# A change to a kernel

A Trainium2 kernel in raw Bass. Each change is traced through the code before it is run; then its result is given, and at the end why.

## The inputs

From the reference program:

~~~python
D_MODEL = 1024
BATCH = 1
SEQ = 256
DEPTH = 2
N_MIXERS = 2
HEAD_DIM = 64
N_HEADS = D_MODEL // HEAD_DIM
N_RWKV = (DEPTH + 1) // 2
N_MOBA = DEPTH // 2
DECAY_LORA = max(32, int(round(1.8 * D_MODEL ** 0.5 / 32)) * 32)
AAA_LORA = max(32, int(round(1.8 * D_MODEL ** 0.5 / 32)) * 32)
GATE_LORA = max(32, int(round(0.6 * D_MODEL ** 0.8 / 32)) * 32)
GN_EPS = HEAD_DIM * 1e-5
MOBA_BLOCK = 256
MOBA_TOPK = 3
Q_CHUNK = 128
ROPE_THETA = 10000.0
D_FF = -(-8 * D_MODEL // (3 * 256)) * 256
ALPHA = (2 * DEPTH) ** 0.25
BETA = (8 * DEPTH) ** -0.25
LN_EPS = 1e-5
DEPTH_2 = 4
N_MIXERS_2 = 3
N_A_LAYERS = (DEPTH_2 + 2) // 3
N_B_LAYERS = (DEPTH_2 + 1) // 3
N_C_LAYERS = DEPTH_2 // 3
RMS_EPS = 1e-6
CONV_W = 3
NA_HEAD_DIM = 64
NA_HEADS = D_MODEL // NA_HEAD_DIM
GRID_W = 64
NA_MAX_ROWS = 8
NA_COLS = 16
NA_QCOLS = 16
NA_SPAN = NA_QCOLS + NA_COLS
HYENA_ORDER = 2
HYENA_BANDS = 16
HYENA_EMB = 1 + 2 * HYENA_BANDS
HYENA_FILTER_HIDDEN = 64
HYENA_DECAY_TARGET = 1e-2
def setup_inputs(seed=0):
    out = dict(first_inputs(seed))
    for name, value in second_inputs(seed + 1).items():
        if name != "x":
            out[name + "_2"] = value
    return out
def setup_inputs(seed=0):
    import zlib
    import numpy as np
    out = dict(_drawn_inputs(seed))
    spreads = {}
    factors = {'rwkv_w1': 3.936,
     'rwkv_w2': 3.85,
     'rwkv_a0': 2.766,
     'rwkv_k_k': 3.86,
     'rwkv_gn_b': 5.739,
     'b_q_norm_g_2': 8.0,
     'b_k_norm_g_2': 8.0,
     'b_rpb_2': 36.557,
     'c_short_b_2': 6.875,
     'c_f_b1_2': 8.0,
     'c_f_b2_2': 8.0,
     'c_f_freq_2': 8.0}
    for name, (base, spread) in spreads.items():
        noise = np.random.default_rng([zlib.crc32(name.encode()), seed]).standard_normal(out[name].shape)
        drawn = base * np.exp(spread * noise) if base else spread * noise
        out[name] = __import__('jax').numpy.asarray(drawn.astype(out[name].dtype))
    for name, factor in factors.items():
        out[name] = (out[name] * factor).astype(out[name].dtype)
    return out
~~~

## The kernel

This version passes the check below. Parts that the changes do not touch are left out, as marked.

~~~python
from contextlib import ExitStack, contextmanager
import numpy as np
import concourse.bass as bass
from concourse import mybir
F32 = mybir.dt.float32
F32R = mybir.dt.float32r
BF16 = mybir.dt.bfloat16
U32 = mybir.dt.uint32
ALU = mybir.AluOpType
ACT = mybir.ActivationFunctionType
AX_X = mybir.AxisListType.X
P = 128
SEQ, D = 256, 1024
TT, KT = SEQ // P, D // P
HEADS, HD = 16, 64
# ... lines 16 to 26 left out
CH = 64
STEPS = (2, 4, 8, 16, 32)
UNITS = 2 * TT
# ... lines 30 to 42 left out
LAYERS = ("rwkv", "ffn", "moba", "ffn", "conv", "ffn", "near", "ffn", "hyena", "ffn", "conv", "ffn")
# ... lines 44 to 56 left out
        before = dict(self.count)
# ... lines 58 to 65 left out
def program(nc, A, out, layers=LAYERS):
# ... lines 67 to 72 left out
    def scope(*tensors):
        with ExitStack() as s:
            return [s.enter_context(nc.sbuf_tensor(n, shape, (dtype or [F32])[0])) for n, shape, *dtype in tensors]
# ... lines 76 to 79 left out
    [ART] = scope(("ar_turned", [P, 2, KT, SEQ]))
    [RHS] = scope(("rhs_rw", [P, TT, 2, KT, HD]))
    ah, al = keep("operand_hi", [P, KT, SEQ], F32R), keep("operand_lo", [P, KT, SEQ], F32R)
    tok = keep("token_scratch", [P, TT, D])
# ... lines 84 to 90 stand in the diff
    stat = keep("stat", [P, 64])
    mom = keep("moments", [P, TT, 2])
    rstd = keep("rstd", [P, 32])
    acc = ctx.enter_context(nc.psum_tensor("acc", [P, 4, 512], F32))
    aux = ctx.enter_context(nc.psum_tensor("aux", [P, 4, 512], F32))
    with ExitStack() as s:
        def rwkv(name, shape, dtype=F32):
            return s.enter_context(nc.sbuf_tensor(name, shape, dtype))
        [TM] = scope(("t_rw", [P, TT, 2, KT, CH]))
        [YF] = scope(("y_rw", [P, TT, D]))
        R, K, V = rwkv("r_rw", [P, TT, D]), rwkv("k_rw", [P, TT, D]), rwkv("v_rw", [P, TT, D])
        IC = rwkv("iclr_rw", [P, TT, D])
        KK = rwkv("kk_rw", [P, TT, D])
        DEC, TMP = scope(("decay_rw", [P, TT, D]), ("tmp_rw", [P, TT, D]))
        AKRK = rwkv("akrk_rw", [P, TT, 2, KT, 2, CH])
        VEC, L1, L2, LW, LA, MU = scope(
# ... lines 107 to 114 stand in the diff
        BTT = rwkv("b_turned", [P, KT, SEQ])
        [FM] = scope(("transition_rw", [P, 2, KT, HD]))
        KTT = rwkv("k_turned", [P, KT, SEQ])
        G2 = rwkv("g2_rw", [P, D])
        G2b = rwkv("g2b_rw", [GLORA - P, D])
        SG, SGb = rwkv("sg_rw", [P, SEQ]), rwkv("sgb_rw", [GLORA - P, SEQ])
        DCOL = rwkv("decay_col", [P, KT, 3])
        KEEP = rwkv("keep_masks", [P, 2, CH])
        I64 = rwkv("ident_64", [P, CH])
# ... lines 124 to 130 stand in the diff
    MIX = [TMP[:].rearrange("p t (k n) -> p (t k) n", n=SEQ), KK[:].rearrange("p t (k n) -> p (t k) n", n=SEQ)]
    HH, HL, SILU, HM, FIRSTG = scope(
        ("hidden_hi", [P, FK, SEQ], F32R), ("hidden_lo", [P, FK, SEQ], F32R),
        ("silu_ff", [P, 2, TT, 256]), ("hidden_ff", [P, 2, TT, 256]), ("first_rms_gain", [P, D]))
    with ExitStack() as s:
# ... lines 136 to 145 left out
        [BIAS] = scope(("bias_at", [P, HEADS, BIAS_W]))
        [BIASL] = scope(("bias_lo", [P, HEADS, BIAS_W], F32R))
    OH, OL, CT, ZT, CV, YT = scope(
        ("conv_hi", [P, KT, SEQ], F32R), ("conv_lo", [P, KT, SEQ], F32R), ("c_conv", [P, KT, SEQ]),
        ("z_conv", [P, KT, SEQ]), ("conv_out", [P, KT, SEQ]), ("y_conv", [P, KT, SEQ]))
    HV, HX1, HX2, HF, EO2, FR, WIN, SKIP, STAGE, DFT, DFTP, DTMP, IDFT, EMBT, FW, FW3, TAPS3, FCOL, H1, ARG, ONES, COL, SGN, NCOL = scope(
# ... lines 152 to 161 left out
    HCV = tok[:].rearrange("p b (k n) -> p b k n", n=SEQ)
# ... lines 163 to 165 left out
    w_used = [sem(f"w_used{s}") for s in range(SLOTS)]
    m = {n: sem(n) for n in (
        "x_in", "x2_in", "rwkv_in", "vec_in", "gn_in", "consts_in", "res_in", "ln_in", "moba_in", "causal_in", "near_in", "bias_in", "bias_masked", "bias_hi_ready", "ident_r_set", "hyena_in", "rev2_in", "fw3_built",
        "halves_set", "presets", "ones_set", "identb_set", "causal_set", "bias_ready",
# ... lines 170 to 178 stand in the diff
        "silu_ready", "hidden_ready", "hidden_turned", "hidden_hi", "hidden_lo", "hidden_last",
        "in_done", "qk_square", "qk_summed", "qk_done", "qk_turned", "qk_copied", "scores_ready", "max_ready", "probs_ready", "probs_normed",
        "probs_turned", "probs_copied_a", "probs_copied_v", "o_ready",
        "c_done", "z_done", "y_done", "conv_hi_done", "conv_lo_done",
# ... lines 183 to 194 left out
    def ps(b):
        return acc[:, b, :] if b < 4 else aux[:, b - 4, :]
    def heads_of(b):
        return ps(b).rearrange("p (k n) -> p k n", k=KT)
    def half_of(s):
        return slice(s * CH, (s + 1) * CH)
    def chunk(t, s):
        return slice(t * P + s * CH, t * P + (s + 1) * CH)
    def head(e, kt):
        return slice((2 * kt + e) * HD, (2 * kt + e + 1) * HD)
    def nth(q, at=None):
        n = q // SLOTS + 1
        return n if at is None else at[0] * (at[1] // SLOTS) + n
# ... lines 208 to 235 left out
    def _(pe):
        due = Tally(pe)
# ... lines 238 to 246 left out
        def block_tokens(q, pair, at=None, operand_half=None, after={}):
            for i in range(4):
                if operand_half and i % 2 == 0:
                    operand_half()
                pe.wait_ge(w_lo[(q + i) % SLOTS], nth(q + i, at))
# ... lines 252 to 256 left out
        def keep_busy(n, bank=7):
            for _ in range(n):
                pe.matmul(ps(bank), ident[:], ident[:].unsqueeze(1).to_broadcast([P, 4, P]), start=True, stop=True)
        def first_block(q, src, turn_after, after):
            keep_busy({"moba": 5, "near": 3}.get(after, 0))
            turn(src, 0)
            keep_busy({"rwkv": 3, "ffn": 0 if src is tok else 3, "moba": 3, "near": 1}.get(after, 0))
# ... lines 264 to 274 left out
        def block_channels(q, pair, operand_waits=False, after={}):
            for i in range(4):
# ... lines 277 to 280 left out
                for kk in range(2):
                    kt = 2 * i + kk
                    for c in range(4):
                        for x, w in PE_PASSES:
                            mm = pe.matmul(acc[:, 2 * pair + c // 2, (c % 2) * SEQ:(c % 2 + 1) * SEQ],
                                           W[w][:, s, kk * 512 + c * P:kk * 512 + (c + 1) * P], (ah, al)[x][:, kt, :],
                                           start=(kt == 0 and c % 2 == 0 and (x, w) == (0, 0)),
                                           stop=(kt == KT - 1 and c % 2 == 1 and (x, w) == (1, 0)), skip_group_check=True)
# ... lines 289 to 291 left out
        def project(q, tiles, hi, lo, before, first=0):
# ... lines 293 to 322 left out
        def rwkv(q):
# ... lines 324 to 385 left out
            for t in range(TT):
                for n, src in enumerate((IC, R, K, KK)):
# ... lines 388 to 393 left out
                        pe.wait_ge(m["rkv_done"], due(m["rkv_done"]))
                    for kt in range(KT):
                        mm = pe.transpose(ps(2 * n + kt // 4)[:, (kt % 4) * P:(kt % 4 + 1) * P], src[:, t, kt * P:(kt + 1) * P], ident[:])
                    mm.then_inc(m["rows_turned"], 1)
# ... lines 398 to 407 stand in the diff
                for kt in range(4 * x, 4 * x + 4):
                    for e, s in ((0, 0), (1, 1), (0, 1), (1, 0)):
                        of, at = half_of(e), chunk(t, s)
                        mm = pe.matmul(ps(b + e)[half_of(s), (kt % 4) * P:(kt % 4 + 1) * P], src[of, kt, at], ART[of, :, kt, at],
                                       start=True, stop=True, skip_group_check=True)
                mm.then_inc(m["rb_ready"] if src is BTT else m["akrk_ready"], 1)
            freed()
            by_own_rows(0, 0)
            freed()
            by_both_rows(2, 0, 0, BTT)
# ... lines 418 to 432 stand in the diff
                for kt in range(KT):
                    for s in range(2):
                        mm = pe.matmul(ps(b)[half_of(s), kt * CH:(kt + 1) * CH], left(half_of(s), t, e, kt), right(half_of(s), t, e, kt),
                                       start=(start and kt == 0), stop=(stop and kt == KT - 1), skip_group_check=True)
                return mm
            matrix = lambda x: lambda of, t, e, kt: x[of, t, e, kt, :]
            tokens = lambda x: lambda of, t, e, kt: x[of, t, head(e, kt)]
# ... lines 440 to 454 stand in the diff
                        mm = pe.matmul(ps(b)[half_of(s), cols], INV[half_of(1 - s), t, e, kt, :], TM[half_of(1 - s), t, e, kt, :],
                                       start=(kt == 0), stop=(kt == KT - 1), skip_group_check=True)
                    if not final:
                        for s in range(2):
                            mm = pe.matmul(ps(b + 1)[half_of(1 - s), cols], TM[half_of(1 - s), t, e, kt, :], INV[half_of(1 - s), t, e, kt, :],
                                           start=(kt == 0), stop=(kt == KT - 1), skip_group_check=True)
                mm.then_inc(m["e_ready"], 1)
# ... lines 462 to 468 stand in the diff
                pe.matmul(ps(6 * t + c), SGb[:, t * P:(t + 1) * P], G2b[:, cs], start=False, stop=True).then_inc(m["gate_ready"], 1)
            def keys_by_values(t):
                if t == 0:
                    pe.wait_ge(m["akrk_copied"], due(m["akrk_copied"]))
                    pe.wait_ge(m["v_centred"], due(m["v_centred"]))
# ... lines 474 to 506 stand in the diff
                                 start=(start and kt == 0), stop=(stop and kt == KT - 1), skip_group_check=True)
            def two_chunks(c, b, left, right, start=True, stop=True):
                for kt in range(KT):
# ... lines 510 to 514 left out
            def by_values(t, b):
                for left, right, first in ((by_key(1), tokens(V), True), (matrix(RBT), matrix(U0), False)):
                    for e in range(2):
                        mm = by_chunks(2 * t + e, b + e, left, right, start=first, stop=False)
                return mm
            def next_state(c):
                for kt in range(KT):
                    for e in range(2):
                        of = half_of(e)
                        mm = pe.matmul(ps(states[c])[of, kt * HD:(kt + 1) * HD], FM[of, c - 1, kt, :], ST[of, c - 1, kt, :], start=False,
                                       stop=(kt == KT - 1), skip_group_check=True)
                mm.then_inc(m["fs_ready"], 1)
            def by_state(c):
                t, s = c // 2, c % 2
                for kt in range(KT):
                    for e in range(2):
                        of = half_of(e)
                        mm = pe.matmul(ps((4, 2)[t] + e)[half_of(s), kt * HD:(kt + 1) * HD], ART[of, 1, kt, chunk(t, s)], ST[of, c - 1, kt, :],
# ... lines 533 to 543 stand in the diff
            by_values(0, 4).then_inc(m["y_started"], 1)
            pe.wait_ge(m["s_ready"], due(m["s_ready"]))
            pe.wait_ge(m["f_copied"], due(m["f_copied"], 2))
            next_state(1)
# ... lines 548 to 551 left out
            for left, right, first in ((tokens(K), tokens(V), True), (tokens(IC), matrix(U0), False)):
# ... lines 553 to 556 left out
            for kt in range(KT):
                for e in range(2):
                    mm = to_channels(3, 7, matrix(WM), matrix(RBT), e, kt, True, True)
# ... lines 560 to 583 left out
        def taps(f, a, c, b):
# ... lines 585 to 588 left out
            for x in range(2):
                of = half_of(x)
                mm = pe.matmul(aux[:, b + x, :], H1[of, a * P:(a + 1) * P], FW3[of, f, cols_of(c)], start=True, stop=True)
# ... lines 592 to 595 left out
        def ffn(q, normed, after, following):
# ... lines 597 to 604 left out
            first_block(q, tok if normed else X, 1 if normed else 3, after)
            with due.loop((FB - 1) // 2, {m["hidden_ready"]: 2 * TT, m["hidden_lo"]: 2}) as i:
                for b in range(2):
                    block_tokens(q + 4 + 4 * b, 1 - b, at=(i, 8))
# ... lines 609 to 614 left out
        def attention(q, near):
# ... lines 616 to 622 left out
            def scores(p):
                for t in range(TT):
                    keys = SEQ if near else (t + 1) * P
                    for h in range(2):
                        of = slice(h * HD, (h + 1) * HD)
                        mm = pe.matmul(aux[:, h, t * SEQ:t * SEQ + keys], QT[of, p, t * P:(t + 1) * P], KTT2[of, p, 0:keys],
                                       start=True, stop=False, skip_group_check=True)
                    for h in range(2):
                        if near:
                            cs = slice((TT - TT * t) * GRID_W, (TT - TT * t) * GRID_W + SEQ)
                            pe.matmul(aux[:, h, t * SEQ:(t + 1) * SEQ], IDR[:], BIASH[:, 2 * p + h, cs], start=False, stop=False,
                                      skip_group_check=True)
                            mm = pe.matmul(aux[:, h, t * SEQ:(t + 1) * SEQ], IDR[:], BIASL[:, 2 * p + h, cs], start=False, stop=True,
                                           skip_group_check=True)
                        else:
                            mm = pe.matmul(aux[:, h, t * SEQ + t * P:t * SEQ + (t + 1) * P], identb[:, 0:P], CAUSAL[:],
                                           start=False, stop=True, skip_group_check=True)
# ... lines 640 to 648 left out
            def values(p):
                pe.wait_ge(m["probs_copied_a"], due(m["probs_copied_a"]))
                pe.wait_ge(m["probs_copied_v"], due(m["probs_copied_v"]))
                for k in range(TT):
                    seen_by = slice(0 if near else k * P, SEQ)
                    for h in range(2):
                        of = slice(h * HD, (h + 1) * HD)
                        mm = pe.matmul(aux[of, 2, seen_by], VTOK[:, k, (2 * p + h) * HD:(2 * p + h + 1) * HD], PT[:, h, k, seen_by],
                                       start=(k == 0), stop=(k == TT - 1), skip_group_check=True)
# ... lines 658 to 671 left out
            for j in range(6):
# ... lines 673 to 679 left out
                else:
                    first_block(q, tok if near else X, 1 if near else 3, "ffn")
# ... lines 682 to 738 left out
        def hyena(q):
            def turn_dft():
                for k in range(4):
                    for t in range(TT):
                        at = k * SEQ + t * P
# ... lines 744 to 846 left out
            turn(tok, 0)
            keep_busy(5)
            turn(tok, 1)
# ... lines 850 to 871 left out
            for t in range(TT):
                turn(tok, t)
            project(q + IN_Q, KT, ah, al, operand_steps())
        for n, kind in enumerate(layers):
            {"rwkv": rwkv, "ffn": lambda q: ffn(q, n > LAYER_NORMS, layers[n - 1], (layers[n + 1:] or (None,))[0]), "moba": lambda q: attention(q, False), "near": lambda q: attention(q, True),
             "conv": lambda q: conv(q, n == LAYER_NORMS), "hyena": hyena}[kind](start[n])
    @block.scalar
    def _(act):
        due = Tally(act)
        def split(q, at=None):
            s = q % SLOTS
            act.wait_ge(w_full[s], 16 * nth(q) if at is None else at[0] * (16 * at[1] // SLOTS) + 16 * nth(q))
            if q >= SLOTS:
                act.wait_ge(w_used[s], nth(q - SLOTS, at))
            act.activation(whi[:, s, :], raw[:, s, :], ACT.Copy).then_inc(w_hi[s], 1)
        def ahead(q, n, at=None):
            for k in range(n):
                if q + k + SLOTS < quarters:
                    split(q + k + SLOTS, at)
        def operand(t):
            for h in range(2):
                act.wait_ge(m["turned"], due(m["turned"]))
                act.activation(ah[:, 4 * h:4 * h + 4, t * P:(t + 1) * P], aux[:, 2 * t + h, :].rearrange("p (k n) -> p k n", n=P), ACT.Copy)\
# ... lines 895 to 898 left out
        def residual(n, q):
            more = n < len(layers) - 1
            rms = more and n >= LAYER_NORMS - 1
            def square(t):
# ... lines 903 to 906 left out
                act.activation(tok[:, t, :], X[:, t, :], ACT.Square, accum_out=stat[:, 56 + t:57 + t]).then_inc(m["square_ready"], 1)
# ... lines 908 to 926 left out
        def rwkv(q):
            def copy_out(dst, c, q):
                act.wait_ge(w_used[q % SLOTS], nth(q))
                for t in range(TT):
                    last = act.activation(dst[:, t, c * 512:(c + 1) * 512], acc[:, 2 * c + t, :], ACT.Copy)
                last.then_inc(m["rkv_done"], 1)
            def mix_hi(src, h):
                act.wait_ge(m["mix_f_ready"], due(m["mix_f_ready"]))
                ks = slice(4 * h, 4 * h + 4)
                act.activation(ah[:, ks, :], MIX[src][:, ks, :], ACT.Copy).then_inc(m["hi_ready"], 1)
# ... lines 937 to 956 left out
            act.activation(LA[0:LORA, :], aux[0:LORA, 1, 0:SEQ], ACT.Copy).then_inc(m["lora_mid"], 1)
# ... lines 958 to 974 left out
            copy_out(V, 0, q + 19)
# ... lines 976 to 984 left out
            copy_out(V, 1, q + 23)
            for t in range(TT):
                for n, dst in enumerate((BTT, ART[:, 1], KTT, ART[:, 0])):
                    act.wait_ge(m["rows_turned"], due(m["rows_turned"]))
                    for h in range(2 - t):
# ... lines 990 to 1020 stand in the diff
                act.wait_ge(m["y_ready"], due(m["y_ready"]))
                act.activation(KK[:, t, :].rearrange("p (e n) -> p e n", e=2), (aux[:, 0:2, :], acc[:, 2:4, :])[t], ACT.Square).then_inc(m["y_squared"], 1)
            both_operands()
            ahead(q + IN_Q, OUT_Q - 4)
# ... lines 1025 to 1030 left out
        def ffn(q, following):
            def silu(q, odd, pair, at=None):
                act.wait_ge(w_used[(q + 3) % SLOTS], nth(q + 3, at))
# ... lines 1034 to 1036 left out
            def hidden_hi(dst, odd):
                act.wait_ge(m["hidden_turned"], due(m["hidden_turned"]))
                act.activation(dst, aux[:, odd, :].rearrange("p (k n) -> p k n", k=2), ACT.Copy).then_inc(m["hidden_hi"], 1)
# ... lines 1040 to 1053 left out
            for k in range(FK - 4):
                ahead(q + FB * 4 + k, 1)
                if k < PAIRS:
                    act.wait_ge(m["bias_masked"], due(m["bias_masked"]))
                    act.activation(BIASH[:, 2 * k:2 * k + 2, :], BIAS[:, 2 * k:2 * k + 2, :], ACT.Copy).then_inc(m["bias_hi_ready"], 1)
        def attention(q, near):
            grid = lambda x: x.rearrange("p (g n) -> p g n", n=GRID_W)
            def copy_turned(dst, backwards):
                for b in range(4):
                    act.wait_ge(m["qk_turned"], due(m["qk_turned"]))
                    for kk in range(2):
                        src = aux[:, b, kk * SEQ:(kk + 1) * SEQ]
                        if backwards:
                            last = act.activation(grid(dst[:, 2 * b + kk, :]), grid(src)[:, :, ::-1], ACT.Copy)
                    if not backwards:
                        last = act.activation(dst[:, 2 * b:2 * b + 2, :], aux[:, b, :], ACT.Copy)
                    last.then_inc(m["qk_copied"], 1)
            if near:
                act.activation(IDR[:], ident[:], ACT.Copy).then_inc(m["ident_r_set"], 1)
            for j in range(5):
                ahead(q + 4 * j, 4)
                if near and j < 4:
                    act.wait_ge(w_used[(q + 4 * j + 3) % SLOTS], nth(q + 4 * j + 3))
                    dst = (QTOK, KTOK)[j // 2]
                    act.activation(dst[:, :, (j % 2) * 512:(j % 2 + 1) * 512], acc[:, 2 * (j % 2):2 * (j % 2) + 2, :], ACT.Copy)
# ... lines 1079 to 1094 left out
            def copy_probs():
                act.wait_ge(m["probs_turned"], due(m["probs_turned"]))
                due(m["probs_turned"])
                if near:
                    act.activation(PT[:, 0], aux[:, 2, :].rearrange("p (k n) -> p k n", k=TT), ACT.Copy).then_inc(m["probs_copied_a"], 1)
                else:
                    act.activation(PT[:, 0, 0, :], aux[:, 2, 0:SEQ], ACT.Copy)
                    act.activation(PT[:, 0, 1, P:SEQ], aux[:, 2, SEQ + P:2 * SEQ], ACT.Copy).then_inc(m["probs_copied_a"], 1)
            def output_hi(p):
                act.wait_ge(m["o_ready"], due(m["o_ready"]))
                src = grid(aux[:, 2, 0:SEQ])
                act.activation(grid(ah[:, p, :]), src[:, :, ::-1] if near else src, ACT.Copy).then_inc(m["hi_ready"], 1)
# ... lines 1107 to 1121 left out
        def conv(q):
            for j in range(6):
                ahead(q + 4 * j, 4)
                if j < 2:
                    act.wait_ge(w_used[(q + 4 * j + 3) % SLOTS], nth(q + 4 * j + 3))
                    act.activation(CT[:, 4 * j:4 * j + 4, :].rearrange("p (b k) n -> p b (k n)", b=2), acc[:, 2 * j:2 * j + 2, :], ACT.Copy)\
                       .then_inc(m["c_done"], 1)
                if j >= 4:
                    act.wait_ge(m["y_done"], due(m["y_done"]))
                    act.activation(OH[:, 4 * (j - 4):4 * (j - 3), :], YT[:, 4 * (j - 4):4 * (j - 3), :], ACT.Copy).then_inc(m["conv_hi_done"], 1)
            ahead(q + IN_Q, OUT_Q - 4)
        def hyena(q):
            def copy_idft():
                act.wait_ge(m["idft_turned"], due(m["idft_turned"]))
                act.activation(IDFT[:].rearrange("p k n -> p (k n)").rearrange("p (b n) -> p b n", b=2), aux[:, 2:4, :], ACT.Copy, scale=1.0 / SEQ)\
# ... lines 1137 to 1146 left out
            def copy_cv(j):
                act.wait_ge(m["cv_turned"], due(m["cv_turned"]))
                dst, c = (HV, HX1, HX2)[j // 2], j % 2
                act.activation(dst[:, :, cols_of(c)], aux[:, 2:4, :], ACT.Copy).then_inc(m["cv_copied"], 1)
            def copy_even(b):
                act.wait_ge(m["freq_ready"], due(m["freq_ready"]))
                due(m["freq_ready"])
                act.activation(EVEN, aux[:, b, :], ACT.Copy).then_inc(m["even_copied"], 1)
# ... lines 1155 to 1168 left out
            inside.update({at: lambda: copy_even(0) for at in ((0, 1), (0, 3), (1, 1), (1, 3), (5, 1), (5, 3))})
# ... lines 1170 to 1180 left out
        for n, kind in enumerate(layers):
            {"rwkv": rwkv, "ffn": lambda q: ffn(q, (layers[n + 1:] or (None,))[0]), "moba": lambda q: attention(q, False),
# ... lines 1183 to 1185 left out
    def _(dve):
        due = Tally(dve)
        def split(q, at=None):
            s = q % SLOTS
            dve.wait_ge(w_hi[s], nth(q, at))
            dve.tensor_tensor(wlo[:, s, :], raw[:, s, :], whi[:, s, :].bitcast(F32), ALU.subtract).then_inc(w_lo[s], 1)
        def ahead(q, n, at=None):
            for k in range(n):
                if q + k + SLOTS < quarters:
                    split(q + k + SLOTS, at)
        def used(q, at=None):
            dve.wait_ge(w_used[q % SLOTS], nth(q, at))
# ... lines 1198 to 1213 left out
        def residual(n, q):
# ... lines 1215 to 1243 left out
            def rms_normed(t):
                dve.wait_ge(m["rstd_ready"], due(m["rstd_ready"]))
                dve.scalar_tensor_tensor(out=tok[:, t, :], in0=X[:, t, :], scalar=rstd[:, t:t + 1], in1=gain[:], op0=ALU.mult, op1=ALU.mult)\
# ... lines 1247 to 1300 left out
        def rwkv(q):
# ... lines 1302 to 1351 left out
            step(dve.tensor_tensor(KK[:], K[:], vec(0), ALU.mult))
            step(dve.tensor_tensor(DEC[:], KK[:], KK[:], ALU.mult))
# ... lines 1354 to 1358 left out
            step(dve.scalar_tensor_tensor(out=tok[:], in0=IC[:], scalar=-1.0, in1=vec(1), op0=ALU.add, op1=ALU.mult))
            dve.scalar_tensor_tensor(out=K[:], in0=tok[:], scalar=1.0, in1=K[:], op0=ALU.add, op1=ALU.mult).then_inc(m["k_and_bonus"], 1)
            dve.wait_ge(m["k_and_bonus"], due(m["k_and_bonus"]))
            dve.wait_ge(m["rstd_ready"], due(m["rstd_ready"]))
            step(dve.tensor_tensor(by_head(KK[:]), by_head(KK[:]), wide(rstd[:], [P, TT * HEADS, HD], 2), ALU.mult))
            step(dve.tensor_tensor(IC[:], KK[:], IC[:], ALU.mult))
            def scaled(t):
# ... lines 1366 to 1372 left out
                dve.scalar_tensor_tensor(out=KK[:, t, :], in0=KK[:, t, :], scalar=-1.0, in1=before, op0=ALU.mult, op1=ALU.mult)\
# ... lines 1374 to 1377 left out
            step(dve.tensor_tensor(tok[:], R[:], vec(2), ALU.mult))
            step(dve.tensor_tensor(tok[:], tok[:], K[:], ALU.mult))
            dve.tensor_reduce(BONUS[:].rearrange("p t h -> p (t h)"), by_head(tok[:]), AX_X, ALU.add).then_inc(m["k_and_bonus"], 1)
            due(m["rows_turned"], 4)
            for n, dst in enumerate((BTT, ART[:, 1], KTT, ART[:, 0])):
                dve.wait_ge(m["rows_turned"], due(m["rows_turned"]))
                dve.tensor_copy(dst[:, 4:8, P:SEQ], ps(2 * n + 1).rearrange("p (k n) -> p k n", n=P)).then_inc(m["rows_copied_v"], 1)
            many = lambda v, n: wide(v, [P, n, CH], 1)
            def set_turned(t, x, b):
                dve.wait_ge(m["rb_ready"], due(m["rb_ready"]))
                ks = slice(4 * x, 4 * x + 4)
                for e in range(2):
                    two = ps(b + e).rearrange("p (k x n) -> p k x n", k=4, x=2)
                    dve.copy_predicated(INVT[:, t, e, ks, :], many(PICK[:, 3, :], 4), two[:, :, 0, :])
# ... lines 1392 to 1402 stand in the diff
                                             KEEP[:].unsqueeze(1).to_broadcast([P, 4, 2, CH]), ALU.mult)
                last.then_inc(m["akrk_copied"], 1)
            def masked_product(g):
                n, u = g // UNITS, g % UNITS
# ... lines 1407 to 1421 stand in the diff
            dve.wait_ge(m["rkv_done"], due(m["rkv_done"], 2))
            of_heads = lambda x: x.rearrange("p (h d) -> p h d", d=HD)
            spread = lambda v: wide(v, [P, HEADS, HD], 2)
            def bonus(t):
                step(dve.tensor_tensor(of_heads(BG[:, t, :]), of_heads(V[:, t, :]), spread(BONUS[:, t, :]), ALU.mult))
            def biased(t):
                if t == 0:
                    dve.wait_ge(m["gn_in"], due(m["gn_in"], 32))
                step(dve.tensor_tensor(BG[:, t, :], BG[:, t, :], GN[:, 1, :], ALU.add))
            def means(t):
                hs = slice(t * HEADS, (t + 1) * HEADS)
                step(dve.tensor_reduce(stat[:, hs], of_heads(V[:, t, :]), AX_X, ALU.add))
                step(dve.tensor_scalar(stat[:, hs], stat[:, hs], 1.0 / HD, None, ALU.mult))
            def centred(t):
                last = dve.tensor_tensor(of_heads(V[:, t, :]), of_heads(V[:, t, :]), spread(stat[:, t * HEADS:(t + 1) * HEADS]), ALU.subtract)
# ... lines 1437 to 1440 left out
            between.update({11 + k: lambda k=k: ahead(q + 20 + k, 1) for k in range(4)})
            for g in range(2, UNITS * len(STEPS)):
                masked_product(g)
                if g in between:
# ... lines 1445 to 1451 stand in the diff
                dve.wait_ge(done, due(done))
                dve.tensor_tensor(ST[:, c - 1], heads_of(states[c - 1]), wide(DCOL[:, :, c - 1], [P, KT, HD], 2), ALU.mult).then_inc(m["s_ready"], 1)
            def transition(c, b):
                dve.tensor_tensor(FM[:, c - 1], heads_of(b), many(I64[:], KT), ALU.add).then_inc(m["f_copied"], 1)
            def by_scores(c, b):
                at = chunk(c // 2, c % 2)
                dve.tensor_tensor(ART[:, 1, :, at], heads_of(b), ART[:, 1, :, at], ALU.add).then_inc(m["z_copied"], 1)
            def variance(t):
                dve.wait_ge(m["y_squared"], due(m["y_squared"]))
                sums = stat[:, t * HEADS:(t + 1) * HEADS]
                step(dve.tensor_reduce(sums, of_heads(KK[:, t, :]), AX_X, ALU.add))
                dve.tensor_scalar(sums, sums, 1.0 / HD, GN_EPS, ALU.mult, ALU.add).then_inc(m["ms_ready"], 1)
                due(m["ms_ready"])
            def scaled_out(t):
# ... lines 1466 to 1469 left out
                step(dve.tensor_tensor(YF[:, t, :], YF[:, t, :], GN[:, 0, :], ALU.mult))
            def with_bonus(t):
                step(dve.tensor_tensor(YF[:, t, :], YF[:, t, :], BG[:, t, :], ALU.add))
            def gated(t):
                for c in range(2):
                    cs = slice(c * 512, (c + 1) * 512)
                    dve.wait_ge(m["gate_ready"], due(m["gate_ready"]))
                    last = dve.tensor_tensor(YF[:, t, cs], ps(6 * t + c), YF[:, t, cs], ALU.mult)
# ... lines 1478 to 1675 left out
        def hyena_tables(k):
            cosine, minus_sine = STAGE[:, :, 0, 1:2].rearrange("p n o -> p (n o)"), STAGE[:, :, 1, 1:2].rearrange("p n o -> p (n o)")
            side, angle, inverse, root, other, by_cos, by_sin, swapped = [COL[:, n, :] for n in range(8)]
# ... lines 1679 to 1711 left out
        def hyena(q):
# ... lines 1713 to 1754 left out
            def gated(n, c):
                cs = cols_of(c)
                for t in range(TT):
                    dve.wait_ge(m["idft_ready"], due(m["idft_ready"]))
                    dst, by = (tok, HX2) if n else (HV, HX1)
# ... lines 1760 to 1829 left out
        for n, kind in enumerate(layers):
# ... lines 1831 to 1833 left out
            else:
                {"rwkv": rwkv, "ffn": lambda q: ffn(q, (layers[n + 1:] or (None,))[0]), "moba": lambda q: attention(q, False),
# ... lines 1836 to 1838 left out
    def _(pool):
        due = Tally(pool)
# ... lines 1841 to 1849 left out
        def load_ln(n):
            load(lng[:], A["ln_g"][n].partition_broadcast(P), m["ln_in"])
            load(lnb[:], A["ln_b"][n].partition_broadcast(P), m["ln_in"])
# ... lines 1853 to 1855 left out
        pool.memset(CUM[:], 0.0).then_inc(m["cum_zeroed"], 1)
        pool.memset(SPAN[:], 0.0).then_inc(m["cum_zeroed"], 1)
# ... lines 1858 to 1864 left out
        pool.wait_ge(m["cum_zeroed"], due(m["cum_zeroed"], 2))
        middle = slice(CH // 2, CH // 2 + CH)
        for s in range(2):
            of = half_of(s)
            load(CUM[of, :, of], A["cum"][middle, :, middle], m["vec_in"])
            load(PICK[of, :, :], A["pick"][of, :, of], m["vec_in"])
            load(LOWT[of, :, :], A["level_masks"][of, 0:len(STEPS), of], m["vec_in"])
            pool.dma_start(I64[of, :], A["ident"][of, of]).then_inc(m["masks_in"], 16)
        for s, t, c, part in ((0, 0, 0, 0), (1, 0, 0, 1), (1, 0, 1, 0), (0, 1, 1, 1), (0, 1, 2, 0), (1, 1, 2, 1)):
            pool.dma_start(SPAN[half_of(s), t, c:c + 1], A["span"][middle, part:part + 1], allow_slow_non_contiguous=True)                .then_inc(m["vec_in"], 16)
# ... lines 1875 to 1879 left out
            pool.wait_ge(m["hidden_lo"], due(m["hidden_lo"]))
        def rwkv():
            pool.wait_ge(m["vec_in"], due(m["vec_in"], 16 * 18))
            pool.wait_ge(m["masks_in"], due(m["masks_in"], 32))
# ... lines 1884 to 1895 stand in the diff
            pool.wait_ge(m["rows_turned"], due(m["rows_turned"], 8))
# ... lines 1897 to 1910 stand in the diff
                pool.tensor_tensor(rstd[:, hs], stat[:, hs], half[:, hs], ALU.pow).then_inc(m["rstd_ready"], 1)
        def before(n):
            pool.wait_ge(m["residual_done"], TT * n)
        def load_moba():
# ... lines 1915 to 1930 left out
        def load_hyena(q):
# ... lines 1932 to 1939 left out
            for t in range(TT):
                of = half_of(t)
                for a in range(2):
                    load_next(STAGE[of, TT + a], A["dft"][a::2, t, 0:5:4, :])
                    load_next(WIN[of, a, :], A["window"][a::2, t, :])
            pool.dma_start(SGN[:], A["dft"][:, 0, 2, 0:1], allow_slow_non_contiguous=True).then_inc(m["hyena_in"], 16)
            for x in range(2):
                of = half_of(x)
                load_next(FW3[of], A["f_w3"][:, :, 0:D].rearrange("o p n -> p o n"))
                load_next(REV3[0][of], A["f_w3"][0, :, D:2 * D])
                load_next(FCOL[of, :], A["f_cols"])
                load_next(FW[0:EMB, 0, of], A["f_w1"])
                load_next(FW[:, 1, of], A["f_w2"])
# ... lines 1953 to 1958 left out
            for x in range(2):
                load(REV3[1][half_of(x)], A["f_w3"][1, :, D:2 * D], m["rev2_in"])
# ... lines 1961 to 1968 left out
        def norms(n):
# ... lines 1970 to 1978 left out
            operands = sum({"rwkv": 8, "hyena": 8, "moba": 4 + PAIRS, "near": 4 + PAIRS}.get(kind, 4) for kind in layers[:n + 1])
            if n + 1 < len(layers):
                pool.wait_ge(m["operand_ready"], operands)
                if n + 1 < LAYER_NORMS:
                    load_ln(n + 1)
# ... lines 1984 to 1986 left out
        inside = {"rwkv": rwkv, "near": near, "hyena": hyena}
# ... lines 1988 to 2104 left out
~~~

## The check

Each version is built for the chip and then run in the instruction-level simulator with its race detector on. The run must end, and the outputs must be finite and agree with the reference within bounds. A version can fail by a data race, a semaphore race, a deadlock, NaN or inf, wrong values, a read of memory that it has not written, or a refusal by the build. The simulator fills memory that was never written with NaN and refuses most reads of bytes that still belong to an earlier tile.

## Change 1, to the kernel above

~~~diff
--- before.py
+++ after.py
@@ -84,7 +84,7 @@
     ident = keep("ident_sb", [P, P])
     identb = keep("identb_sb", [P, P], BF16)
     taps = keep("taps_sb", [P, 2, 3, KT])
-    [NM0] = scope(("n_first", [P, 2, KT, P]))
+    [INVS] = scope(("n_swapped", [P, TT, 2, KT, CH]))
     lng = keep("ln_gain", [P, D])
     lnb = keep("ln_bias", [P, D])
     half = keep("minus_half", [P, 32])
@@ -107,8 +107,7 @@
             ("vec_rw", [P, 3, D]), ("l1_rw", [P, KT, 2 * LORA + GLORA]), ("l2_rw", [LORA + 1, 2, D]),
             ("lora_w", [LORA + 1, SEQ]), ("lora_a", [LORA + 1, SEQ]), ("mu_sb", [P, 6, KT]))
         WM, U0, ST = scope(("w_rw", [P, TT, 2, KT, HD]), ("u_rw", [P, TT, 2, KT, HD]), ("state_rw", [P, 3, KT, HD]))
-        [NM1] = scope(("n_second", [P, 2, KT, P]))
-        SPARE, INV, INVT = rwkv("n_room", [P, 2, KT, P]), rwkv("inv_rw", [P, TT, 2, KT, CH]), rwkv("invt_rw", [P, TT, 2, KT, CH])
+        NM, INV, INVT = rwkv("n_rw", [P, TT, 2, KT, CH]), rwkv("inv_rw", [P, TT, 2, KT, CH]), rwkv("invt_rw", [P, TT, 2, KT, CH])
         RBT = rwkv("rb_rw", [P, TT, 2, KT, CH])
         CUM, SPAN = scope(("cum_rw", [P, 2, P]), ("span_rw", [P, TT, 3]))
         [BG] = scope(("bonus_gate", [P, TT, D]))
@@ -124,7 +123,7 @@
         PICK = rwkv("pick_masks", [P, 4, CH], U32)
         LOWT = rwkv("low_turned", [P, len(STEPS), CH])
         BONUS = rwkv("bonus_rw", [P, TT, HEADS])
-    GN, NM = tok, (NM0, NM1)
+    GN = tok
     K_FLAT = KTT[:].rearrange("p k n -> p (k n)")
     DECAYS = [(K_FLAT[:, 0:D], K_FLAT[:, D:2 * D], tok[:, 0, :]), (VEC[:, 1, :], VEC[:, 0, :], tok[:, 1, :])]
     XT, XX = IC[:].rearrange("p t (k n) -> p (t k) n", n=SEQ), DEC[:].rearrange("p t (k n) -> p (t k) n", n=SEQ)
@@ -170,9 +169,9 @@
         "gain_in", "half_done", "residual_done", "ln_done", "square_ready", "eps_added", "ms_ready", "rstd_ready", "token_ready", "turned", "hi_ready", "operand_ready", "dve_step",
         "mix_f_ready", "mix_ready", "rkv_done", "lora1_ready", "lora_mid", "lora2_ready", "lora_out", "cum_ready", "span_ready",
         "exp_ready", "k_and_bonus", "scaled_ready",
-        "cum_zeroed", "masks_in", "masks_built", "t_reset", "n_zeroed",
+        "cum_zeroed", "masks_in", "masks_built", "t_reset",
         "rows_turned", "rows_copied_a", "rows_copied_v",
-        "n_ready", "rb_ready", "rb_copied", "akrk_ready", "akrk_copied", "inv_set",
+        "n_ready", "n_swapped", "rb_ready", "rb_copied", "akrk_ready", "akrk_copied", "inv_set",
         "t_ready", "t_copied", "e_ready", "e_copied",
         "gate_ready", "v_centred", "av_ready", "rhs_copied", "w_ready", "w_copied", "u_ready", "u_copied",
         "f_ready", "f_copied", "z_ready", "z_copied", "g_ready", "s_ready", "fs_ready", "y_started", "y_ready", "y_squared",
@@ -398,10 +397,10 @@
             def freed():
                 pe.wait_ge(m["rows_copied_a"], due(m["rows_copied_a"]))
                 pe.wait_ge(m["rows_copied_v"], due(m["rows_copied_v"]))
-            def by_own_rows(b, t, swapped=0):
+            def by_own_rows(b, t):
                 for kt, e, s in each():
                     of, at = half_of(e), chunk(t, s)
-                    mm = pe.matmul(ps(b + e)[half_of(s ^ swapped), kt * CH:(kt + 1) * CH], ART[of, 0, kt, at], BTT[of, kt, at], start=True, stop=True,
+                    mm = pe.matmul(ps(b + e)[half_of(s), kt * CH:(kt + 1) * CH], ART[of, 0, kt, at], BTT[of, kt, at], start=True, stop=True,
                                    skip_group_check=True)
                 mm.then_inc(m["n_ready"], 1)
             def by_both_rows(b, t, x, src):
@@ -418,15 +417,12 @@
             freed()
             by_both_rows(4, 0, 1, BTT)
             freed()
-            by_own_rows(6, 0, swapped=1)
+            by_own_rows(6, 1)
             pe.wait_ge(m["e_copied"], 2)
-            by_own_rows(0, 1)
+            by_both_rows(0, 1, 0, BTT)
             pe.wait_ge(m["rb_copied"], due(m["rb_copied"]))
-            by_both_rows(2, 1, 0, BTT)
+            by_both_rows(2, 1, 1, BTT)
             pe.wait_ge(m["rb_copied"], due(m["rb_copied"]))
-            by_both_rows(4, 1, 1, BTT)
-            pe.wait_ge(m["inv_set"], due(m["inv_set"], 2))
-            by_own_rows(6, 1, swapped=1)
             last = len(STEPS) - 1
             def by_chunks(u, b, left, right, start=True, stop=True):
                 t, e = u // 2, u % 2
@@ -440,15 +436,17 @@
             by_key = lambda n: lambda of, t, e, kt: AKRK[of, t, e, kt, n, :]
             def product(u):
                 for kt in range(KT):
-                    mm = pe.matmul(ps(u % 2)[:, kt * CH:(kt + 1) * CH], NM[u // 2][:, u % 2, kt, :], INVT[:, u // 2, u % 2, kt, :],
-                                   start=(kt == 0), stop=(kt == KT - 1))
+                    for s in range(2):
+                        of = half_of(s)
+                        mm = pe.matmul(ps(4 + u % 2)[half_of(1 - s), kt * CH:(kt + 1) * CH], NM[of, u // 2, u % 2, kt, :], INVT[of, u // 2, u % 2, kt, :],
+                                       start=(kt == 0), stop=(kt == KT - 1), skip_group_check=True)
                 mm.then_inc(m["t_ready"], 1)
             def step_ready(copies):
                 pe.wait_ge(m["t_copied"], due(m["t_copied"]))
                 pe.wait_ge(m["e_copied"], due(m["e_copied"], copies))
             def extension(u, final=False):
                 t, e = u // 2, u % 2
-                b = 2 + u if final else 2 + 2 * (u % 2)
+                b = (6, 7, 0, 1)[u] if final else (6, 0)[u % 2]
                 for kt in range(KT):
                     cols = slice(kt * CH, (kt + 1) * CH)
                     for s in range(2):
@@ -462,7 +460,7 @@
             def keys(k):
                 if k:
                     pe.wait_ge(m["akrk_copied"], due(m["akrk_copied"]))
-                by_both_rows(6, k // 2, k % 2, KTT)
+                by_both_rows(2, k // 2, k % 2, KTT)
             def gate(t, c):
                 cs = slice(c * 512, (c + 1) * 512)
                 pe.matmul(ps(6 * t + c), SG[:, t * P:(t + 1) * P], G2[:, cs], start=True, stop=False)
@@ -474,33 +472,33 @@
                 else:
                     pe.wait_ge(m["rhs_copied"], due(m["rhs_copied"]))
                 for e in range(2):
-                    mm = by_chunks(2 * t + e, 6 + e, by_key(0), tokens(V))
+                    mm = by_chunks(2 * t + e, 2 + e, by_key(0), tokens(V))
                 mm.then_inc(m["av_ready"], 1)
             pe.wait_ge(m["e_copied"], 2 * TT)
             product(0)
             product(1)
             pe.wait_ge(m["rb_copied"], due(m["rb_copied"], 2))
-            pe.wait_ge(m["inv_set"], due(m["inv_set"], 2))
+            pe.wait_ge(m["inv_set"], due(m["inv_set"], UNITS))
             with due.loop(last, {m["t_copied"]: UNITS, m["e_copied"]: 2 * UNITS}):
                 for u in range(UNITS):
                     step_ready(2)
+                    extension(u)
                     product((u + 2) % UNITS)
-                    extension(u)
             for u in range(UNITS):
                 step_ready(2 if u < 2 else 1)
+                extension(u, final=True)
                 if u < 2:
                     product(u + 2)
-                extension(u, final=True)
                 keys(u)
             for u in range(UNITS):
                 if u >= 2:
                     pe.wait_ge(m["e_copied"], due(m["e_copied"]))
-                by_chunks(u, u, matrix(INVT), tokens(KK)).then_inc(m["w_ready"], 1)
+                by_chunks(u, 4 + u, matrix(INVT), tokens(KK)).then_inc(m["w_ready"], 1)
             for t in range(TT):
                 keys_by_values(t)
             pe.wait_ge(m["rhs_copied"], due(m["rhs_copied"]))
             for u in range(UNITS):
-                by_chunks(u, 4 + u, matrix(INVT), matrix(RHS)).then_inc(m["u_ready"], 1)
+                by_chunks(u, u, matrix(INVT), matrix(RHS)).then_inc(m["u_ready"], 1)
             def to_channels(c, b, left, right, e, kt, start, stop):
                 t, of = c // 2, half_of(c % 2)
                 return pe.matmul(ps(b)[half_of(e), kt * HD:(kt + 1) * HD], left(of, t, e, kt), right(of, t, e, kt),
@@ -533,11 +531,10 @@
                                        start=False, stop=(kt == KT - 1), skip_group_check=True)
                 if s:
                     mm.then_inc(m["y_ready"], 1)
-            pe.wait_ge(m["w_copied"], due(m["w_copied"], 2))
+            pe.wait_ge(m["u_copied"], due(m["u_copied"], 2))
             two_chunks((0, 1), states, tokens(K), tokens(V), stop=False)
-            pe.wait_ge(m["u_copied"], due(m["u_copied"], 2))
             two_chunks((0, 1), states, tokens(IC), matrix(U0), start=False).then_inc(m["g_ready"], 1)
-            pe.wait_ge(m["w_copied"], due(m["w_copied"], 2))
+            pe.wait_ge(m["w_copied"], due(m["w_copied"], UNITS))
             pe.wait_ge(m["u_copied"], due(m["u_copied"], 2))
             two_chunks((1, 2), (2, 6), matrix(WM), tokens(IC)).then_inc(m["f_ready"], 1)
             two_chunks((1, 2), (3, 7), matrix(WM), matrix(RBT)).then_inc(m["z_ready"], 1)
@@ -990,31 +987,27 @@
                         last = act.activation(dst[:, 4 * h:4 * h + 4, t * P:(t + 1) * P], ps(2 * n + h).rearrange("p (k n) -> p k n", n=P), ACT.Copy)
                     last.then_inc(m["rows_copied_a"], 1)
             for t in range(TT):
-                act.wait_ge(m["n_ready"], due(m["n_ready"], 1 + t))
-                if t == 0:
-                    act.wait_ge(m["n_zeroed"], due(m["n_zeroed"], TT))
+                act.wait_ge(m["n_ready"], due(m["n_ready"]))
                 for e in range(2):
-                    for s in range(2):
-                        last = act.activation(NM[t][half_of(s), e, :, half_of(1 - s)], heads_of(e)[half_of(s)], ACT.Copy)
-                    last.then_inc(m["e_copied"], 1)
+                    act.activation(NM[:, t, e], heads_of(6 * t + e), ACT.Copy).then_inc(m["e_copied"], 1)
             def rhs(t):
                 act.wait_ge(m["av_ready"], due(m["av_ready"]))
                 for e in range(2):
-                    last = act.activation(RHS[:, t, e], heads_of(6 + e), ACT.Copy)
+                    last = act.activation(RHS[:, t, e], heads_of(2 + e), ACT.Copy)
                 last.then_inc(m["rhs_copied"], 1)
             ahead(q + 20, 4)
             last = len(STEPS) - 1
             for g in range(UNITS * len(STEPS)):
                 n, u = g // UNITS, g % UNITS
                 t, e = u // 2, u % 2
-                b = 2 + u if n == last else 2 + 2 * (g % 2)
+                b = (6, 7, 0, 1)[u] if n == last else (6, 0)[g % 2]
                 act.wait_ge(m["e_ready"], due(m["e_ready"]))
                 act.activation(INVT[:, t, e], heads_of(b), ACT.Copy).then_inc(m["e_copied"], 1)
                 if n < last:
                     act.activation(INV[:, t, e], heads_of(b + 1), ACT.Copy).then_inc(m["e_copied"], 1)
             for u in range(UNITS):
                 act.wait_ge(m["w_ready"], due(m["w_ready"]))
-                act.activation(WM[:, u // 2, u % 2], heads_of(u), ACT.Copy).then_inc(m["w_copied"], 1)
+                act.activation(WM[:, u // 2, u % 2], heads_of(4 + u), ACT.Copy).then_inc(m["w_copied"], 1)
             for t in range(TT):
                 rhs(t)
             for t in range(TT):
@@ -1392,11 +1385,11 @@
                     last = dve.tensor_tensor(RBT[:, t, e, ks, :], two[:, :, 1, :], many(KEEP[:, 1, :], 4), ALU.mult)
                 last.then_inc(m["rb_copied"], 1)
             def set_inverse(t):
-                dve.wait_ge(m["n_ready"], due(m["n_ready"], 2))
+                dve.wait_ge(m["n_swapped"], due(m["n_swapped"], 32))
                 for e in range(2):
-                    dve.copy_predicated(INV[:, t, e], many(PICK[:, 2, :], KT), heads_of(6 + e)).then_inc(m["inv_set"], 1)
+                    dve.copy_predicated(INV[:, t, e], many(PICK[:, 2, :], KT), INVS[:, t, e]).then_inc(m["inv_set"], 1)
             def set_keys(k):
-                t, x, b = k // 2, k % 2, 6
+                t, x, b = k // 2, k % 2, 2
                 dve.wait_ge(m["akrk_ready"], due(m["akrk_ready"]))
                 for e in range(2):
                     last = dve.tensor_tensor(AKRK[:, t, e, 4 * x:4 * x + 4], ps(b + e).rearrange("p (k x n) -> p k x n", k=4, x=2),
@@ -1407,15 +1400,15 @@
                 if g == 0 or g >= UNITS:
                     dve.wait_ge(m["t_reset"], due(m["t_reset"], 1 if g else TT))
                 dve.wait_ge(m["t_ready"], due(m["t_ready"]))
-                dve.copy_predicated(TM[:, u // 2, u % 2], many(LOWT[:, n, :].bitcast(U32), KT), heads_of(g % 2)).then_inc(m["t_copied"], 1)
+                dve.copy_predicated(TM[:, u // 2, u % 2], many(LOWT[:, n, :].bitcast(U32), KT), heads_of(4 + g % 2)).then_inc(m["t_copied"], 1)
             dve.wait_ge(m["masks_built"], due(m["masks_built"], 2))
             dve.wait_ge(m["presets"], due(m["presets"], 4))
             set_turned(0, 0, 2)
             set_turned(0, 1, 4)
+            set_turned(1, 0, 0)
             set_inverse(0)
-            set_turned(1, 0, 2)
             masked_product(0)
-            set_turned(1, 1, 4)
+            set_turned(1, 1, 2)
             masked_product(1)
             set_inverse(1)
             dve.wait_ge(m["k_and_bonus"], due(m["k_and_bonus"]))
@@ -1445,7 +1438,7 @@
                     between[g]()
             for u in range(UNITS):
                 dve.wait_ge(m["u_ready"], due(m["u_ready"]))
-                dve.tensor_copy(U0[:, u // 2, u % 2], heads_of(4 + u)).then_inc(m["u_copied"], 1)
+                dve.tensor_copy(U0[:, u // 2, u % 2], heads_of(u)).then_inc(m["u_copied"], 1)
             states = (0, 1, 6)
             def state(c):
                 done = m["g_ready"] if c == 1 else m["fs_ready"]
@@ -1884,12 +1877,10 @@
             pool.tensor_copy(KEEP[:], PICK[:, 0:2, :]).then_inc(m["masks_built"], 1)
             pool.tensor_tensor(LOWT[:], LOWT[:], I64[:].unsqueeze(1).to_broadcast([P, len(STEPS), CH]), ALU.subtract).then_inc(m["masks_built"], 1)
             rsqrt(32)
-            pool.memset(NM0[:], 0.0).then_inc(m["n_zeroed"], 1)
             pool.wait_ge(m["scaled_ready"], due(m["scaled_ready"], 8))
             for x in (INVT, INV):
                 if x is INV:
                     pool.wait_ge(m["k_and_bonus"], due(m["k_and_bonus"], 2))
-                    pool.memset(NM1[:], 0.0).then_inc(m["n_zeroed"], 1)
                 for t in range(TT):
                     pool.tensor_copy(x[:, t].rearrange("p e k n -> p (e k) n"), I64[:].unsqueeze(1).to_broadcast([P, HEADS, CH]))\
                         .then_inc(m["presets"], 1)
@@ -1897,14 +1888,18 @@
             for t in range(TT):
                 pool.tensor_copy(TM[:, t].rearrange("p e k n -> p (e k) n"), I64[:].unsqueeze(1).to_broadcast([P, HEADS, CH]))\
                     .then_inc(m["t_reset"], 1)
+            for t in range(TT):
+                pool.wait_ge(m["e_copied"], due(m["e_copied"], 2))
+                for s in range(2):
+                    pool.dma_start(INVS[half_of(1 - s), t], NM[half_of(s), t]).then_inc(m["n_swapped"], 16)
+            pool.wait_ge(m["inv_set"], due(m["inv_set"], UNITS))
+            load_ln(0)
             for k, name in enumerate(("gn_g", "gn_b")):
                 load(GN[:, k, :], A[name].partition_broadcast(P), m["gn_in"])
             for g in range(UNITS * (len(STEPS) - 1)):
                 u = g % UNITS
                 pool.wait_ge(m["e_ready"], due(m["e_ready"]))
                 pool.tensor_copy(TM[:, u // 2, u % 2], I64[:].unsqueeze(1).to_broadcast([P, KT, CH])).then_inc(m["t_reset"], 1)
-            pool.wait_ge(m["t_ready"], due(m["t_ready"], UNITS * len(STEPS)))
-            load_ln(0)
             for t in range(TT):
                 hs = slice(t * HEADS, (t + 1) * HEADS)
                 pool.wait_ge(m["ms_ready"], due(m["ms_ready"]))
~~~

### Trace

1. The hunks, in order.
 - `INVS` [P,TT,2,KT,CH] replaces scoped `NM0`, in front of `lng`/`lnb`.
 - `NM` [P,TT,2,KT,CH] replaces `NM1` and `SPARE`; `GN = tok`.
 - Semaphores: `n_zeroed` goes, `n_swapped` comes.
 - PE: `by_own_rows` goes to banks 0/1 (t=0) and 6/7 (t=1), with no swapped copies. RB products go to banks 2, 4, 0, 2. `product` becomes 64-row pieces in banks 4/5, extensions use 6/7 and 0/1, keys and AV 2/3, W 4..7, U 0..3.
 - ACT: copies whole `NM` and uses the new banks.
 - DVE: `set_inverse` reads `INVS` after `n_swapped`, in a new order.
 - Pool: memsets go, four DMAs NM→INVS come, `load_ln(0)` moves up behind `inv_set`.

2. Space and aliasing. `scope` closes its stack on return, so scoped tensors lie over whatever is allocated next. `INVS` is 2·2·8·64·4 = 8192 bytes a partition, exactly `lng` plus `lnb` at 4096 each. `NM` is 8192, the size `SPARE` had, so INV and INVT keep their places and space is neutral.

3. Does the early `load_ln(0)` overwrite a live `INVS`? It stands after `pool.wait_ge(m["inv_set"], due(m["inv_set"], UNITS))`, that is 4. The four increments are the four predicated copies that read INVS, so the wait closes it.

4. `NM` now lies over `VEC[:, 0]` and `VEC[:, 1]` (4096 bytes each). ACT writes it after `n_ready`, which follows PE's `freed()`, whose `rows_copied_v` comes from DVE copies placed after `scaled` and after the `vec(2)` step. `VEC[:, 2]` is under INV, preset after `k_and_bonus` 2. Closed as far as the lines are printed.

5. Contents of `NM`. `by_own_rows` writes each half `s`, each `e` and each `kt`; ACT copies all 128 partitions. The removed memsets are not needed, since `product` no longer reads the zero blocks: rows `half_of(s)` give output `half_of(1 - s)`, the same product as the old off-diagonal matrix. `start` at kt=0 occurs once for each half, and PSUM clearing goes by quadrant, so the second start does not clear the first half's bits.

6. RB banks. PE waits `e_copied` 2 before banks 0/1 are rewritten, `rb_copied` 1 before bank 2, `rb_copied` 2 before products in 4/5. `e_copied` 4 frees 6/7; `rb_copied` 4 frees 0..3. `set_turned` reads 2, 4, 0, 2 in that order, matching PE.

7. Extension loop. `due` starts `e_copied` at 0 while four NM copies were counted, so waits trail by two extensions.
 - First trip: u=0 waits 2, u=1 waits 4, u=2 waits 6 (extension 0 copied, banks 6/7 free), u=3 waits 8 (extension 1, banks 0/1).
 - A middle trip's u=0 waits 10: extension 2 copied, 6/7 free.
 - Final u=0 waits 34 of 36: extension 14 copied, bank 6 free. u=1 waits 36, bank 7 free. u=2 and u=3 wait 37 and 38, banks 0 and 1 free.
 - `product(u+2)` follows `t_copied` of unit u, which shared its bank 4+u%2. Its INVT is ready: at u=2 unit 0 needs count 6.

8. Later banks. W in 4..7: products were copied by the fourth `t_copied`, and finals 0 and 1 by 37 and 38. AV in 2/3 waits all `akrk_copied`. U in 0..3 needs finals 2 and 3 (39, 40) and both `rhs_copied`. States 0 and 1 wait `u_copied` 2; banks 2, 3, 6, 7 wait `u_copied` 4 and `w_copied` 4. No conflict is left here.

9. Deadlock? DVE's `set_inverse(0)` needs Pool's first DMAs, which need `e_copied` 2, `rows_turned` 8 and the TM resets; none depends on set_inverse. `set_inverse(1)` follows masked_product(1), whose product needs only `e_copied` 4 and `rb_copied` 2. PE then waits `inv_set` 4. No cycle.

10. Operands of the DMA: a 64-partition row of 1024 contiguous fp32 on both sides, moved between partition halves, which a DMA may do. The predicated copy's tensors all start at partition 0. INV, under U0, and NM, under WM, are overwritten only after PE work that follows `inv_set` 4, which follows the DMA reads. Legal and ordered.

11. The `n_swapped` count. Pool runs, for each t, `wait_ge(e_copied, ...)` at 2 then 4, and two DMAs `.then_inc(m["n_swapped"], 16)`. Pool never waits for the t=0 pair to land. DVE waits 32 in `set_inverse(0)`, 64 in `set_inverse(1)`. Four DMAs feed one semaphore, 64 in all. Can the t=1 pair help meet 32?

12. Is the t=1 pair held until `set_inverse(0)` has passed? Its gate is `e_copied` 4, from ACT's copies of banks 6/7 after `n_ready` 2. PE issues `by_own_rows(6, 1)` after `freed()` and before any wait on `rb_copied`. ACT's path has no wait on DVE's `set_inverse`. So nothing printed holds it.

13. So both pairs can be in flight together. The Trainium skill's DMA page says each DMA's engines post their +1s independently, that DMAs sharing one semaphore can fill an earlier wait's count, and that one queue does not order completions. For example, one t=0 DMA at 16, the other at 12 and 4 early t=1 increments make 32 while part of `INVS[:, 0]` has not landed. DVE would then read stale bytes there. The wait for 64 is the full total and is sound.

14. Could issue on one Pool queue order it? The same page denies that for completion. Elsewhere distinct waits have distinct semaphores (`vec_in`/`masks_in`, `hyena_in`/`rev2_in`), and their printed totals are whole counts; `n_swapped` lacks that.

15. Weighing: banks, aliasing and arithmetic close. The one open place is the partial wait for 32 on `n_swapped`, which different increments can meet. It is forecast to be reported as a semaphore race; a simulator that treats one queue's DMAs as completing in order would let it through.

Verdict before the run: it fails with a semaphore race (chance of passing: 24 in 100).

### Result

The version failed with a semaphore race.

~~~text
SemaphoreRace: DVE (I-11111) waits for semaphore $173 n_swapped >= 32, which can be met by Pool (I-13447) (incremented it to 16), Pool (I-13448) (incremented it to 32) and also by Pool (I-13450) (incremented it to 48), Pool (I-13451) (incremented it to 64): on hardware the wait may pass after either.
~~~

## Trying a fix

Steps 11 to 13 found it. The message's I-13447 and I-13448 are the t=0 pair, counted to 32; I-13450 and I-13451 are the t=1 pair, to 64. Nothing orders the second pair after the first, so Pool has to await 32 before issuing it.

~~~diff
--- before.py
+++ after.py
@@ -1893,4 +1893,5 @@
                 for s in range(2):
                     pool.dma_start(INVS[half_of(1 - s), t], NM[half_of(s), t]).then_inc(m["n_swapped"], 16)
+                pool.wait_ge(m["n_swapped"], due(m["n_swapped"], 32))
             pool.wait_ge(m["inv_set"], due(m["inv_set"], UNITS))
             load_ln(0)
~~~

Pool's waits are for 32 and then 64, each the whole of what has been issued by then. The t=1 increments now come after the two that `set_inverse(0)` counts. The transfers need nothing from DVE once issued, so no cycle forms, and no tile or semaphore is added. The remaining risk is a second fault hidden by the first, in the moved banks or the overlaid `INVS` and `NM`; the trace found none. Chance of passing: 85 in 100.

The patched version passed the check.

The run confirms the trace's cause for the printed check; the patched version was not run on a chip. The wait cures the race but gives up the overlap of the two DMA pairs. On the second trip it is redundant: the wait for `inv_set` 4 already implies 64. "Pool has to await 32" is too strong: a semaphore for each `t` would also do, and would keep the overlap.

## Why change 1 failed

One rule decides it: where a wait for at least a count counts DMA increments, an increment outside the count is safe only if it is ordered after the wait or after the increments counted. The Trainium skill's DMA page gives the ground: a DMA's 16 engines post independently. Before the change PE wrote the swapped copies and counted them on `n_ready`, in its program order, with no DMA. On a chip `copy_predicated` could take unlanded `INVS[:, 0]`; this kernel on a chip is not run.

The trace in hindsight. The forecast was right, and by the true cause. Steps 11 to 13 decided it; step 12's claim that nothing holds the second pair agrees with the message.

Step 7 is false at "unit 0 needs count 6": `product` reads `NM` and `INVT` but not `INV`, and ACT copies `INVT` first, so 4 + 1 = 5 is the need and 6 is what the wait gives. Step 11 is false at "Pool never waits for the t=0 pair to land": the later `inv_set` wait for 4 implies it, though only after the t=1 pair is issued.

Step 14 is false at "Elsewhere distinct waits have distinct semaphores": ACT's `split` waits on the same `w_full[s]` again and again, at 16 times a rising `nth(q)`. Such waits are sound where the later increments are ordered as the rule asks; the lines that issue those loads are left out.

Step 15's doubt about one queue ordering completions is settled for the checker by the message. Step 4 rested partly on left-out lines. The patched version keeps the traced bank numbers and overlays.

To carry over. When a change puts several DMAs on one semaphore, check every wait for less than the total: unless the later DMAs are held until that wait has passed, or until the DMAs it counts have landed, their increments can meet it. One semaphore for each waited group removes that.
